# A change to a kernel

A Trainium2 kernel in Tile for eight cores. Each change is traced through the code before it is run; then its result is given, and at the end why.

## The inputs

From the reference program:

~~~python
D_MODEL = 1024
BATCH = 1
SEQ = 1024
DEPTH = 1
CTX_LEN = 256
GRID_W = 64
D_MIX = D_MODEL
D_CONV = D_MIX // 2
D_RWKV = D_MIX - D_CONV
RWKV_HEAD = 64
RWKV_HEADS = D_RWKV // RWKV_HEAD
W_LORA = 64
A_LORA = 64
G_LORA = 128
N_DIR = 2
D_FF = ((8 * D_MODEL // 3 + 127) // 128) * 128
PROJ = 3 * D_CONV + 3 * D_RWKV + W_LORA + A_LORA + G_LORA
RMS_EPS = 1e-6
GN_EPS = 64e-5
DECAY_SCALE = math.exp(-0.5)
kernel_name = "hybrid_conv_rwkv7_convffn_dit"
_drawn_inputs = setup_float32
def setup_float32(seed: int = 0) -> dict:
    key = jax.random.key(0)
    ks = jax.random.split(key, 32)
    L, D = DEPTH, D_MODEL
    def nrm(k, shape, s):
        return jax.random.normal(k, shape, jnp.float32) * s
    return {
        "x": nrm(ks[0], (BATCH, SEQ, D), 1.0),
        "c": nrm(ks[1], (BATCH, D), 1.0),
        "ctx": nrm(ks[2], (BATCH, CTX_LEN, D), 1.0),
        "c_ctx": nrm(ks[3], (D,), 1.0),
        "ada_w": nrm(ks[4], (L, D, 6 * D), 0.5 * D ** -0.5),
        "ada_b": nrm(ks[5], (L, 6 * D), 0.01),
        "norm1_g": 1.0 + nrm(ks[6], (L, D), 0.1),
        "norm2_g": 1.0 + nrm(ks[7], (L, D), 0.1),
        "w_in": nrm(ks[8], (L, D, PROJ), D ** -0.5),
        "conv_a_w": nrm(ks[9], (L, 3, D_CONV), 3 ** -0.5),
        "rw_w0": nrm(ks[10], (L, N_DIR, D_RWKV), 0.5),
        "rw_w_up": nrm(ks[11], (L, N_DIR, W_LORA, D_RWKV), 0.5 * W_LORA ** -0.5),
        "rw_a0": nrm(ks[12], (L, N_DIR, D_RWKV), 0.5),
        "rw_a_up": nrm(ks[13], (L, N_DIR, A_LORA, D_RWKV), 0.5 * A_LORA ** -0.5),
        "rw_k_k": 0.85 + nrm(ks[14], (L, D_RWKV), 0.05),
        "rw_k_a": 1.0 + nrm(ks[15], (L, D_RWKV), 0.05),
        "rw_r_k": nrm(ks[16], (L, RWKV_HEADS, RWKV_HEAD), 0.1),
        "rw_g_up": nrm(ks[17], (L, G_LORA, D_RWKV), G_LORA ** -0.5),
        "rw_ln_g": 1.0 + nrm(ks[18], (L, D_RWKV), 0.1),
        "rw_ln_b": nrm(ks[19], (L, D_RWKV), 0.01),
        "w_out": nrm(ks[20], (L, D_MIX, D), D_MIX ** -0.5),
        "ffn_w_up": nrm(ks[21], (L, D, 2 * D_FF), D ** -0.5),
        "ffn_conv_w": nrm(ks[22], (L, 3, 3, D_FF), 1.0 / 3.0),
        "ffn_conv_b": nrm(ks[23], (L, D_FF), 0.01),
        "ffn_w_down": nrm(ks[24], (L, D_FF, D), D_FF ** -0.5),
        "final_g": 1.0 + nrm(ks[25], (D,), 0.1),
    }
def setup_float32(seed=0):
    import zlib
    import numpy as np
    out = dict(_drawn_inputs(seed))
    spreads = {}
    factors = {'ctx': 8.0,
     'c_ctx': 8.0,
     'ada_b': 3.781,
     'rw_w0': 2.974,
     'rw_w_up': 7.774,
     'rw_k_k': 56.182,
     'rw_k_a': 8.0,
     'rw_ln_g': 5.422,
     'rw_ln_b': 58.955,
     'ffn_conv_b': 33.278}
    for name, (base, spread) in spreads.items():
        noise = np.random.default_rng([zlib.crc32(name.encode()), seed]).standard_normal(out[name].shape)
        drawn = base * np.exp(spread * noise) if base else spread * noise
        out[name] = __import__('jax').numpy.asarray(drawn.astype(out[name].dtype))
    for name, factor in factors.items():
        out[name] = (out[name] * factor).astype(out[name].dtype)
    return out
def setup_inputs():
    return {k: jnp.asarray(v).astype(jnp.bfloat16) for k, v in setup_float32(0).items()}
~~~

## The kernel

This version passes the check below. Parts that the changes do not touch are left out, as marked.

~~~python
import numpy as np
import ml_dtypes
import concourse.bass as bass
import concourse.tile as tile
from concourse.libnrt import PhysicalAddress, get_dma_mask_from_physical, logical_to_physical_core_id
from concourse import mybir
from concourse.kernels.custom_comms.mesh import tile_mesh_allgather_device, tile_mesh_alltoall_device
AX = ("core_a", "core_b", "hbm")
BF = mybir.dt.bfloat16
F32 = mybir.dt.float32
AF = mybir.ActivationFunctionType
OP = mybir.AluOpType
X = mybir.AxisListType.X
GROUPS = [list(range(8))]
C = float(np.exp(-0.5))
NT = 10
FF = 352
FT = [(0, 128), (128, 128), (256, 96)]
def input_shard_spec():
    s = (None, None, AX)
    return {
        "ada_w": s, "ada_b": (None, AX), "conv_a_w": s,
        "rw_w0": s, "rw_w_up": (None, None, None, AX), "rw_a0": s, "rw_a_up": (None, None, None, AX),
        "rw_k_k": (None, AX), "rw_k_a": (None, AX), "rw_r_k": (None, AX, None), "rw_g_up": s,
        "rw_ln_g": (None, AX), "rw_ln_b": (None, AX),
        "ffn_conv_w": (None, None, None, AX), "ffn_conv_b": (None, AX),
    }
# ... lines 28 to 32 left out
    def put(name, a):
        where[name] = (sum(p.shape[1] for p in parts), a.shape[1])
        parts.append(a.astype(np.float32))
# ... lines 36 to 52 left out
def kernel(tc, ins, outs):
    nc = tc.nc
    V, A, P, G, SP = nc.vector, nc.scalar, nc.tensor, nc.gpsimd, nc.sync
# ... lines 56 to 59 left out
    def act(o, i, func=AF.Identity, bias=0.0, scale=1.0, **kw):
        A.activation(out=o, in_=i, func=func, bias=bias, scale=scale, **kw)
    from contextlib import ExitStack
    es = ExitStack()
    pp = es.enter_context(tc.tile_pool(name="pp", bufs=1))
    ps = es.enter_context(tc.psum_pool(name="ps", bufs=5))
    pscan = es.enter_context(tc.psum_pool(name="pscan", bufs=1))
    pacc = es.enter_context(tc.psum_pool(name="pacc", bufs=2))
    cst = pp.tile([128, cst_np.shape[1]], BF, name="cst")
    def K(name):
        o, n = where[name]
        return cst[:, o:o + n]
    def psum(shape, dt=F32, name="ps"):
        return ps.tile(shape, dt, name=name, tag="ps")
    ET = mybir.EngineType
    esB = ExitStack()
    pB = esB.enter_context(tc.tile_pool(name="pB", bufs=1))
    esA = ExitStack()
    pA = esA.enter_context(tc.tile_pool(name="pA", bufs=1))
    esX = ExitStack()
    pX = esX.enter_context(tc.tile_pool(name="pX", bufs=1))
    mhalf = pp.tile([128, 16], F32, name="mhalf")
    def rsqrt(o, i, n):
        return G.tensor_tensor(out=o, in0=i, in1=mhalf[:, 0:n], op=OP.pow)
    front = tc.manual_schedule(engines={ET.Pool, ET.DVE, ET.Activation, ET.SP, ET.PE})
    front.__enter__()
    crow = pX.tile([32, 128], BF, name="crow")
    A.dma_start(out=crow[0:8, :], in_=ins["c"][0, :].rearrange("(k p) -> k p", p=128))
    A.dma_start(out=crow[8:16, :], in_=ins["c_ctx"][:].rearrange("(k p) -> k p", p=128))
    A.dma_start(out=cst[:, 0:256], in_=cst_dram[:, 0:256])
    A.dma_start(out=crow[16:24, :], in_=ins["norm1_g"][0, :].rearrange("(k p) -> k p", p=128))
    A.dma_start(out=crow[24:32, :], in_=ins["norm2_g"][0, :].rearrange("(k p) -> k p", p=128))
    aw = pX.tile([128, 8, 768], BF, name="aw")
# ... lines 93 to 95 left out
    ab = pX.tile([128, 768], BF, name="ab")
    V.memset(ab[:], 0.0)
    A.dma_start(out=ab[0:1, :], in_=ins["ada_b"][0:1, :])
    xr = []
    def load_x(t):
        xt = pX.tile([128, 1024], BF, name=f"xt{t}")
        src = ins["ctx"][0, t * 128:(t + 1) * 128, :] if t < 2 else ins["x"][0, (t - 2) * 128:(t - 1) * 128, :]
        xr.append(xt)
        return SP.dma_start(out=xt[:], in_=src)
# ... lines 105 to 107 left out
    wup = pp.tile([128, 128], BF, name="wup")
    aup = pp.tile([128, 128], BF, name="aup")
    w0row = pp.tile([128, 128], BF, name="w0row")
# ... lines 111 to 113 left out
    up = pB.tile([128, 1026], BF, name="up")
    G.memset(up[:, 0:1], 0.0)
    G.memset(up[:, 1025:1026], 0.0)
    AR = pB.tile([128, 2, 1280], BF, name="AR")
    pc = psum([128, 32], BF, name="pc")
    P.transpose(pc[:], crow[:], K("ident")[0:32, 0:32])
    sg0 = pX.tile([128, 16], F32, name="sg0")
    act(sg0[:], pc[:, 0:16], AF.Tanh, scale=0.5)
    ct = pp.tile([128, 32], BF, name="ct")
    V.tensor_copy(out=ct[:], in_=pc[:])
    n1, n2 = ct[:, 16:24], ct[:, 24:32]
    sc2 = pX.tile([128, 2, 8], BF, name="sc2")
    chalf = pX.tile([128, 16], F32, name="chalf")
    V.tensor_scalar(out=chalf[:], in0=pc[:, 0:16], scalar1=0.5, scalar2=None, op0=OP.mult)
    V.scalar_tensor_tensor(out=sc2[:].rearrange("p v k -> p (v k)"), in0=sg0[:], scalar=1.0, in1=chalf[:], op0=OP.add, op1=OP.mult)
# ... lines 129 to 134 left out
    mc = pp.tile([128, 12], F32, name="mc")
    mall = pp.tile([128, 8, 12], F32, name="mall")
    mcol = mall[:].rearrange("p r (j v) -> p (r j) v", v=2)
    s1 = pp.tile([128, 8, 2], F32, name="s1")
    s2 = pp.tile([128, 8], F32, name="s2")
    V.tensor_copy(out=mc[:], in_=pmc[:].rearrange("p j v -> p (j v)"))
    tile_mesh_allgather_device(tc, mall[:], mc[:], "R p f -> S p R f", replica_groups=GROUPS)
    sent = pp.tile([128, 1], F32, name="sent")
    sent_i = G.memset(sent[:], 0.0)
    gate_i = load_x(6)
    tc.add_manual_dep(gate_i.ins, sent_i.ins.name, mybir.DependencyInfo(mybir.DependencyClass.Sync, mybir.DependencyReason.DATA), reason="exchange first")
    for t in range(7, 10):
        load_x(t)
    win = pA.tile([128, 8, 640], BF, name="win")
    wsrc = ins["w_in"][0, :, :].rearrange("(k p) c -> p k c", p=128)
    def load_w(j, blk):
        SP.dma_start(out=win[:, :, j * 64:(j + 1) * 64], in_=wsrc[:, :, bass.ds(pid * 64 + blk * 512, 64)])
# ... lines 152 to 154 left out
    def dup(name, src):
        t = pp.tile([128, 1], BF, name=name)
        for h in (0, 1):
            SP.dma_start(out=t[h * 64:(h + 1) * 64, :], in_=src)
        return t
    a0 = pp.tile([128, 1], BF, name="a0")
# ... lines 161 to 172 left out
    gup = pp.tile([128, 64], BF, name="gup")
    SP.dma_start(out=gup[:], in_=ins["rw_g_up"][0, :, :])
    lng = pp.tile([128, 64], BF, name="lng")
    lnb = pp.tile([128, 64], BF, name="lnb")
    SP.dma_start(out=lng[:], in_=ins["rw_ln_g"][0:1, :].to_broadcast([128, 64]))
    SP.dma_start(out=lnb[:], in_=ins["rw_ln_b"][0:1, :].to_broadcast([128, 64]))
    cw = pp.tile([128, 3], BF, name="cw")
    SP.dma_start(out=cw[64:128, :], in_=ins["conv_a_w"][0, :, :].rearrange("k c -> c k"))
    fcw = pp.tile([128, 3, 9], BF, name="fcw")
    fcb = pp.tile([128, 3], BF, name="fcb")
# ... lines 183 to 185 left out
    wo = pp.tile([128, 8, 1024], BF, name="wo")
# ... lines 187 to 189 left out
    wf = pp.tile([128, 8, 704], BF, name="wf")
# ... lines 191 to 193 left out
    xo = pp.tile([128, 1024], BF, name="xo")
    SP.dma_start(out=xo[:], in_=ins["x"][0, bass.ds(pid * 128, 128), :])
    fg = pp.tile([128, 1024], BF, name="fg")
    SP.dma_start(out=fg[:], in_=ins["final_g"][:].unsqueeze(0).to_broadcast([128, 1024]))
    h_t = pA.tile([128, 8, 1280], BF, name="h_t")
    ta = pA.tile([128, 1280], BF, name="ta")
    kkr = pA.tile([128, 1280], BF, name="kkr")
    sq = pA.tile([128, 1280], BF, name="sq")
    k2 = pB.tile([128, 1280], BF, name="k2")
    vcx = pB.tile([128, 1280], BF, name="vcx")
    r2 = pB.tile([128, 1280], BF, name="r2")
    ss = pp.tile([128, 16], F32, name="ss")
    rs = pp.tile([128, 16], F32, name="rs")
    V.memset(ss[:], 1.0)
    CH = [(0, 256), (256, 512), (768, 512)]
    TG = [(0, 2), (2, 4), (6, 4)]
    fl = lambda t_: t_[:].rearrange("p a b -> p (a b)")
    lo, hi = slice(0, 64), slice(64, 128)
    def square(t):
        if t in (3, 6):
            junk = pX.tile([128, 1024], BF, name="junkv", tag="junkv")
            V.scalar_tensor_tensor(out=junk[:], in0=xr[t][:], scalar=1.0, in1=xr[t][:], op0=OP.mult, op1=OP.mult, accum_out=ss[:, t:t + 1])
        else:
            junk = pX.tile([128, 1024], BF, name="junk", tag="junk")
            act(junk[:], xr[t][:], AF.Square, accum_out=ss[:, t:t + 1])
    def roots(t0, n=2):
        V.tensor_scalar(out=rs[:, t0:t0 + n], in0=ss[:, t0:t0 + n], scalar1=1.0 / 1024, scalar2=1e-6, op0=OP.mult, op1=OP.add)
        rsqrt(rs[:, t0:t0 + n], rs[:, t0:t0 + n], n)
    xns = {}
    def scale(t0):
        for t in (t0, t0 + 1):
            xns[t] = pX.tile([128, 1024], BF, name="xn", tag="xn", bufs=4)
            V.tensor_scalar(out=xns[t][:], in0=xr[t][:], scalar1=rs[:, t:t + 1], scalar2=None, op0=OP.mult)
    def turn(t0, bnk, per, i0):
        for t in (t0, t0 + 1):
            i = i0 + t - t0
            for k in range(8):
                P.transpose(bnk[k // per][:, k % per, i * 128:(i + 1) * 128], xns[t][:, k * 128:(k + 1) * 128], K("ident"))
    def modulate(bnk, per, o, n, a, ks, on_act):
        for k in ks:
            hv, pv_ = h_t[:, k, o:o + n], bnk[k // per][:, k % per, :]
            if k in on_act:
                act(hv, pv_, AF.Identity, scale=s1[:, k, a:a + 1], bias=mcol[:, k, a:a + 1])
            else:
                V.tensor_scalar(out=hv, in0=pv_, scalar1=s1[:, k, a:a + 1], scalar2=mcol[:, k, a:a + 1], op0=OP.mult, op1=OP.add)
    def bank(pool, tag, per, n):
        return pool.tile([128, per, n], BF, name="pt", tag=tag)
    def proj(col, ch, pool=None, ks=range(8), p=None):
        o, n = ch
        if p is None:
            p = pool.tile([128, n], F32, name="pj", tag="pS") if pool else psum([128, n], name="pj")
        for k in ks:
            P.matmul(p[:], lhsT=win[:, k, col * 128:(col + 1) * 128], rhs=h_t[:, k, o:o + n], start=k == 0, stop=k == 7)
        return p
    def proj_wa(ch):
        cs = slice(ch[0], ch[0] + ch[1])
        p = proj(3, ch)
        act(ta[lo, cs], p[lo, :], AF.Tanh)
        V.tensor_copy(out=ta[hi, cs], in_=p[hi, :])
    def proj_rk(ch):
        cs = slice(ch[0], ch[0] + ch[1])
        p = proj(0, ch)
        A.copy(out=k2[hi, cs], in_=p[hi, :])
        V.tensor_copy(out=k2[lo, cs], in_=p[hi, :])
        if ch[0]:
            A.copy(out=r2[lo, cs], in_=p[lo, :])
        def rest(late=False):
            V.tensor_scalar(out=kkr[:, cs], in0=k2[:, cs], scalar1=kk_w[:], scalar2=None, op0=OP.mult)
            V.tensor_tensor(out=sq[:, cs], in0=kkr[:, cs], in1=kkr[:, cs], op=OP.mult)
            r2_ = lambda: V.tensor_copy(out=r2[hi, cs], in_=p[lo, :])
            if ch[0]:
                r2_()
        return rest
    def proj_v(ch):
        p = proj(1, ch)
        A.copy(out=vcx[:, ch[0]:ch[0] + ch[1]], in_=p[:])
    for t in (0, 1, 2, 4, 5, 7, 8, 9):
        square(t)
# ... lines 272 to 278 left out
        V.scalar_tensor_tensor(out=s1[:, :, a], in0=mcol[:, 8:16, a], scalar=1.0, in1=n1, op0=OP.add, op1=OP.mult)
    scale(2)
    b1 = [bank(ps, "ps", 2, 512) for _ in range(3)] + [bank(pscan, "pS", 2, 512)]
    turn(2, b1, 2, 0)
    modulate(b0, 4, 0, 256, 1, range(3), ())
# ... lines 284 to 288 left out
    roots(6)
    proj_wa(CH[0])
    scale(6)
    b2 = [bank(pacc, "acc", 4, 256) for _ in range(2)]
    modulate(b1, 2, 256, 512, 0, range(8), (4, 5, 6, 7))
    roots(8)
    keys0 = proj_rk(CH[0])
    turn(6, b2, 4, 0)
    scale(8)
    proj_v(CH[0])
    modulate(b2, 4, 768, 256, 0, range(8), (4, 5, 6, 7))
    proj_wa(CH[1])
    keys1 = proj_rk(CH[1])
    b3 = [bank(ps, "ps", 4, 256) for _ in range(2)]
    turn(8, b3, 4, 0)
    modulate(b3, 4, 1024, 256, 0, range(8), (5, 6, 7))
    keys0()
    keys1()
    proj_v(CH[1])
    V.scalar_tensor_tensor(out=s2[:], in0=mcol[:, 32:40, 0], scalar=1.0, in1=n2, op0=OP.add, op1=OP.mult)
    bm = pB.tile([128, NT, 2, 2, 64], BF, name="bm")
    vm = pB.tile([128, NT, 2, 64], BF, name="vm")
    T = pB.tile([128, 2, NT, 128], BF, name="T")
    rkp = pB.tile([128, 1024], BF, name="rkp")
# ... lines 313 to 317 left out
        G.tensor_copy(out=T[:, d], in_=K("ident").unsqueeze(1).to_broadcast([128, NT, 128]))
    gdr = nc.dram_tensor("gate_rows", [2, 1024], F32)
    gb = []
    for i in (0, 1):
        SP.dma_start(out=gdr[i, :].rearrange("(k p) -> p k", p=128), in_=mcol[:, 16 + 24 * i:24 + 24 * i, 0])
        g = pp.tile([128, 1024], F32, name=f"gb{i}")
        SP.dma_start(out=g[:], in_=gdr[i:i + 1, :].to_broadcast([128, 1024]))
        gb.append(g)
    esX.close()
    esE = ExitStack()
    pE = esE.enter_context(tc.tile_pool(name="pE", bufs=1, reuse_waits="tile"))
    fd = pp.tile([128, 1, 9, 128], BF, name="fd")
    gp = pp.tile([128, 3, 18, 66], BF, name="gp")
    ac = [pp.tile([128, 8, 128], BF, name=f"ac{j}") for j in range(3)]
    fcw32 = pp.tile([128, 3, 9], F32, name="fcw32")
    cb = pB.tile([128, 1024], BF, name="cb")
    gs = pB.tile([128, 1024], BF, name="gs")
    be = pB.tile([128, 1280], BF, name="be")
    ka = pB.tile([128, 1280], BF, name="ka")
    vt = pB.tile([128, NT, 64], BF, name="vt")
    dst = pB.tile([128, 20], F32, name="dst")
    aT = pE.tile([128, 1280], BF, name="aT")
    sgt = pE.tile([128, NT, 128], BF, name="sgt")
    kkn = pE.tile([128, 1280], BF, name="kkn")
    kss = pE.tile([128, NT], F32, name="kss")
    krs = pE.tile([128, NT], F32, name="krs")
    dg = pE.tile([128, NT, 128], BF, name="dg")
    ei = pE.tile([128, NT, 128], BF, name="ei")
    ee = pE.tile([128, NT, 128], BF, name="ee")
    ev = pE.tile([128, NT, 128], BF, name="ev")
    t1 = pE.tile([128, 1280], BF, name="t1")
    t2 = pE.tile([128, 1280], BF, name="t2")
    omk = pE.tile([128, 1], F32, name="omk")
    kaf = pE.tile([128, 1], F32, name="kaf")
    def decay_in(i):
# ... lines 353 to 358 left out
        halve(i, sgt[:, t0:t0 + tn, :], p[:])
        o, n = CH[i]
        p = psum([128, n], name="pa")
        P.matmul(p[:], lhsT=aup[:], rhs=ta[:, o:o + n], start=True, stop=True)
        act(p[:], p[:], AF.Tanh, bias=a0h[:], scale=0.5)
        if i == 1:
            return lambda: halve(i, aT[:, o:o + n], p[:])
        halve(i, aT[:, o:o + n], p[:])
    def halve(i, o, t_):
        if i != 1:
            act(o, t_, AF.Identity, scale=0.5, bias=half[:])
        else:
            V.tensor_scalar(out=o, in0=t_, scalar1=0.5, scalar2=0.5, op0=OP.mult, op1=OP.add)
    def decay_out(t0):
        p = psum([128, 2, 256], name="pcum")
        for i in (0, 1):
            for d in (0, 1):
                P.matmul(p[d * 64:(d + 1) * 64, i, :], lhsT=sgt[:, t0 + i, d * 64:(d + 1) * 64],
                         rhs=K("tri")[:, d * 256:(d + 1) * 256], start=True, stop=True)
        act(ee[:, t0:t0 + 2, :], p[:, :, 128:256], AF.Exp, scale=-C)
        act(ev[:, t0:t0 + 2, :], p[:, :, 0:128], AF.Exp, scale=C)
        act(ei[:, t0:t0 + 2, :], p[:, :, 0:128], AF.Exp, scale=-C)
    def norms_in(t0, tn):
        r = slice(t0, t0 + tn)
        pss = psum([128, tn], name="pss")
        for t in range(t0, t0 + tn):
            P.matmul(pss[:, t - t0:t - t0 + 1], lhsT=sq[:, t * 128:(t + 1) * 128], rhs=K("half")[:, 0:1], start=True, stop=True)
        V.tensor_scalar(out=kss[:, r], in0=pss[:], scalar1=1e-24, scalar2=None, op0=OP.max)
        rsqrt(krs[:, r], kss[:, r], tn)
    def norms_dg(t0, tn):
        for t in range(t0, t0 + tn):
            V.tensor_scalar(out=dg[:, t, :], in0=K("ident"), scalar1=krs[:, t:t + 1], scalar2=None, op0=OP.mult)
    def norms_out(t0, tn, late=False):
        p = psum([128, tn, 128], name="pkn")
        P.matmul(p[:], lhsT=K("ones"), rhs=dg[:, t0:t0 + tn, :], start=True, stop=True)
        cs = slice(t0 * 128, (t0 + tn) * 128)
        f = lambda: V.tensor_tensor(out=kkn[:, cs], in0=kkr[:, cs], in1=p[:].rearrange("p a b -> p (a b)"), op=OP.mult)
        if late:
            return f
        f()
    def proj_conv(ch, p, ks=range(4, 8)):
        o, n = ch
        proj(2, ch, None, ks, p)
        A.copy(out=cb[hi, o - 256:o - 256 + n], in_=p[lo, :])
        return lambda: V.tensor_tensor(out=up[hi, o - 255:o - 255 + n], in0=p[hi, :], in1=vcx[hi, o:o + n], op=OP.mult)
    def alpha_beta(a, b):
        cs = slice(a, b)
        V.tensor_tensor(out=AR[:, 0, cs], in0=kkn[:, cs], in1=fl(ee)[:, cs], op=OP.mult)
        V.tensor_tensor(out=be[:, cs], in0=t2[:, cs], in1=fl(ev)[:, cs], op=OP.mult)
    def rho(a, b):
        V.tensor_tensor(out=AR[:, 1, a:b], in0=r2[:, a:b], in1=fl(ei)[:, a:b], op=OP.mult)
    def values():
        pv = psum([128, NT, 64], BF, name="pv")
        for t in range(NT):
            P.transpose(pv[:, t, :], vcx[lo, t * 128:(t + 1) * 128], K("ident")[0:64, 0:64])
        A.copy(out=vt[:], in_=pv[:])
    a0h = pE.tile([128, 1], F32, name="a0h")
    half = pp.tile([128, 1], F32, name="half")
    V.tensor_scalar(out=a0h[:], in0=a0[:], scalar1=0.5, scalar2=None, op0=OP.mult)
    G.memset(half[:], 0.5)
    V.tensor_scalar(out=omk[:], in0=ka_w[:], scalar1=-1.0, scalar2=1.0, op0=OP.mult, op1=OP.add)
    V.tensor_copy(out=kaf[:], in_=ka_w[:])
# ... lines 421 to 424 left out
    decay_out(0)
    proj_wa(CH[2])
    late_a()
    decay_out(2)
# ... lines 429 to 431 left out
    V.tensor_tensor(out=t2[:, 0:768], in0=kkn[:, 0:768], in1=aT[:, 0:768], op=OP.mult)
    alpha_beta(0, 768)
    keys2 = proj_rk(CH[2])
    G.tensor_scalar(out=t1[:, 0:768], in0=aT[:, 0:768], scalar1=kaf[:], scalar2=omk[:], op0=OP.mult, op1=OP.add)
    G.tensor_tensor(out=t1[:, 0:768], in0=t1[:, 0:768], in1=k2[:, 0:768], op=OP.mult)
    decay_in(2)
    def warm(n):
        p = psum([128, 512], name="pw")
        for _ in range(n):
            P.matmul(p[:], lhsT=K("zero"), rhs=cst[:, 0:512], start=True, stop=True)
    def bwd(ap, t0):
        hi_ = 3 if t0 < 2 else 23 - 2 * t0
        return ap[:, hi_:(hi_ - 4 if hi_ > 3 else None):-1]
    eic = ei[:].rearrange("p a (c i) -> p (a c) i", i=64)
    def proj_g(ch, ks, p=None):
        o, n = ch
        p = proj(4, ch, None, ks, p)
        if ks[-1] == 7:
            act(p[:], p[:], AF.Tanh, scale=0.5)
            act(gs[:, o - 256:o - 256 + n], p[:], AF.Identity, scale=0.5, bias=half[:])
        return p
    esD = ExitStack()
    pD = esD.enter_context(tc.tile_pool(name="pD", bufs=1, reuse_waits="tile", side="right"))
    def acc(shape, dt=F32, name="acc"):
        return pacc.tile(shape, dt, name=name, tag="acc")
    ORD = [4, 5, 6, 7, 3, 8, 2, 9]
    pos = {t: i for i, t in enumerate(ORD)}
    bc = lambda a, n=8: a.unsqueeze(2).to_broadcast([128, n, 64])
    bl = lambda a: a.unsqueeze(1).to_broadcast([128, 8, 64])
    TT = pD.tile([128, 2, NT, 128], BF, name="TT")
    pmx = pD.tile([128, NT, 2, 4, 128], BF, name="pmx")
    rhsA = pB.tile([128, 2, NT, 128], BF, name="rhsA")
    kt = pB.tile([128, 2, NT, 128], BF, name="kt")
# ... lines 465 to 472 left out
        def mask():
            o = pmx[:, t0:t0 + n, j].rearrange("p t (q d) c -> p t q d c", d=2)[:, :, q0:q1, d, :]
            m = K(f"mask{j}").rearrange("p (q d c) -> p q d c", q=2, d=2)[:, q0:q1, d, :]
            V.tensor_tensor(out=o, in0=p[:], in1=m.unsqueeze(1).to_broadcast([128, n, nq, 128]), op=OP.mult)
        return mask
    def unit_diag(t0, tn, d=slice(0, 2)):
        o = pmx[:, t0:t0 + tn, 0, d, :]
        V.tensor_tensor(out=o, in0=o, in1=K("ident").unsqueeze(1).unsqueeze(1).to_broadcast([128, tn, d.stop - d.start, 128]), op=OP.add)
    def first_t(t0, tn, d=slice(0, 2)):
        V.tensor_tensor(out=TT[:, d, t0:t0 + tn, :].rearrange("p d t c -> p t d c"), in0=pmx[:, t0:t0 + tn, 0, d, :],
                        in1=K("pair").unsqueeze(1).unsqueeze(1).to_broadcast([128, tn, d.stop - d.start, 128]), op=OP.mult)
    def alpha_tokens(t0):
        p = psum([128, 2, 128], BF, name="ptA")
        for i in (0, 1):
            P.transpose(p[:, i, :], AR[:, 0, (t0 + i) * 128:(t0 + i + 1) * 128], K("ident"))
        A.copy(out=rhsA[:, :, t0:t0 + 2, 0:64], in_=p[:].rearrange("p t (d c) -> p d t c", d=2))
    def akv(t0):
        p = psum([128, 2, 2, 64], name="pLV")
        for i in (0, 1):
            for d in (0, 1):
                P.matmul(p[:, d, i, :], lhsT=pmx[:, t0 + i, 1, d, :], rhs=vt[:, t0 + i, :], start=True, stop=True)
        A.copy(out=rhsA[:, :, t0:t0 + 2, 64:128], in_=p[:])
    def key_tokens(t0):
        p = psum([128, 2, 2, 128], BF, name="ptK")
        for i in (0, 1):
            P.transpose(p[:, 0, i, :], ka[:, (t0 + i) * 128:(t0 + i + 1) * 128], K("ident"))
            P.transpose(p[:, 1, i, :], be[:, (t0 + i) * 128:(t0 + i + 1) * 128], K("ident"))
        A.copy(out=kt[:, :, t0:t0 + 2, :], in_=p[:])
        for c, r in enumerate((lo, hi)):
            G.tensor_copy(out=bm[r, t0:t0 + 2, c], in_=kt[r, 1, t0:t0 + 2].rearrange("p t (d c) -> p t d c", d=2))
    WN = {4: 0, 6: 0}
    UNITS = [(0, 0, 6), (1, 0, 6), (0, 6, 4), (1, 6, 4)]
    class Level:
        def __init__(self, n):
            self.n, self.W, self.y = n, {}, {}
        def half(self, ap, h):
            return ap.rearrange("p (b h n) -> p b h n", h=2, n=self.n)[:, :, h, :]
        def halfg(self, ap, h):
            return ap.rearrange("p g (b h n) -> p g b h n", h=2, n=self.n)[:, :, :, h, :]
        def comp(self, ap):
            return ap.rearrange("p g (b n) -> p g b n", n=self.n)
        def one(self, ap):
            return ap.rearrange("p (b n) -> p b n", n=self.n)
        def prepare(self, u):
            d, p0, tn = UNITS[u]
            k = 2 * (WN[tn] % 4)
            WN[tn] += 1
            if tn == 6:
                w = gp[:].rearrange("p a b c -> p (a b c)")[:, k * 384:k * 384 + 768]
            else:
                w = ac[k // 4][:].rearrange("p a b -> p (a b)")[:, k % 4 * 256:k % 4 * 256 + 512]
            w = w.rearrange("p (t c) -> p t c", t=tn)
            G.tensor_copy(out=self.halfg(w, 1 - d), in_=self.half(K("ident"), 1 - d).unsqueeze(1).to_broadcast([128, tn, 64 // self.n, self.n]))
            self.W[u] = w
        def correct(self, u):
            d, p0, tn = UNITS[u]
            n = self.n
            pY = psum([128, tn, 64], name="pY")
            for i in range(tn):
                P.matmul(self.one(pY[:, i, :]), lhsT=pmx[:, p0 + i, 0, d, :], rhs=self.half(T[:, d, p0 + i, :], d), start=True, stop=True)
            m = self.one(K(f"lev{n}_{d}")).unsqueeze(1).to_broadcast([128, tn, 64 // n, n])
            V.tensor_tensor(out=self.halfg(self.W[u], d), in0=self.comp(pY[:]), in1=m, op=OP.mult)
        def apply(self, u):
            d, p0, tn = UNITS[u]
            W = self.W[u]
            if self.n < 32:
                pT = psum([128, tn, 64], name="pT")
                for i in range(tn):
                    P.matmul(self.one(pT[:, i, :]), lhsT=TT[:, d, p0 + i, :], rhs=self.half(W[:, i, :], d), start=True, stop=True)
                A.copy(out=self.halfg(T[:, d, p0:p0 + tn], d), in_=self.comp(pT[:]))
            pq = psum([128, tn, 64], name="pTT")
            for i in range(tn):
                P.matmul(self.one(pq[:, i, :]), lhsT=W[:, i, :], rhs=self.half(TT[:, d, p0 + i, :], 1 - d), start=True, stop=True)
            o = self.halfg(TT[:, d, p0:p0 + tn], 1 - d)
            if u == 7:
                V.tensor_copy(out=o, in_=self.comp(pq[:]))
            else:
                A.copy(out=o, in_=self.comp(pq[:]))
    rkh = pD.tile([128, 1], BF, name="rkh")
    cd = fd[:, 0, 0:3, 0:64]
    def bonus_gate():
        pgt = psum([128, 8, 64], name="pgate")
        pb = pscan.tile([128, 8], F32, name="pbon", tag="pS")
        for t in range(2, NT):
            ts_ = slice((t - 2) * 128, (t - 1) * 128)
            P.matmul(pb[:, pos[t]:pos[t] + 1], lhsT=rkp[:, ts_], rhs=rkh[:], start=True, stop=True)
            P.matmul(pgt[:, pos[t], :], lhsT=gs[:, ts_], rhs=gup[:], start=True, stop=True)
        A.copy(out=bon[:], in_=pb[:])
        A.copy(out=gt[:], in_=pgt[:])
    def bonus_gate_late():
        G.tensor_tensor(out=lg[:], in0=gt[:], in1=bl(lng[:]), op=OP.mult)
        for q, ts_ in ((slice(0, 4), slice(4, 8)), (slice(4, 6), slice(3, 9, 5)), (slice(6, 8), slice(2, 10, 7))):
            G.tensor_tensor(out=bg[:, q, :], in0=vt[:, ts_, :], in1=bc(bon[:, q], q.stop - q.start), op=OP.mult)
        G.tensor_tensor(out=bg[:], in0=bg[:], in1=bl(lnb[:]), op=OP.add)
        G.tensor_tensor(out=bg[:], in0=bg[:], in1=gt[:], op=OP.mult)
    def conv(h):
        p = acc([128, 512], name="pcv")
        for k in range(3):
            P.matmul(p[64:128, :], lhsT=cd[64:128, k, :], rhs=up[64:128, h * 512 + k:h * 512 + k + 512], start=k == 0, stop=k == 2)
        return lambda: V.tensor_tensor(out=Y[64:128, h * 4:(h + 1) * 4, :].rearrange("p a b -> p (a b)"), in0=p[64:128, :], in1=cb[64:128, h * 512:(h + 1) * 512], op=OP.mult)
    def first(u):
        d, p0, tn = UNITS[u]
        l1 = Level(1)
        p = psum([128, tn, 64], name="pT")
        for i in range(tn):
            P.matmul(l1.one(p[:, i, :]), lhsT=TT[:, d, p0 + i, :], rhs=l1.half(K("ident"), d), start=True, stop=True)
        A.copy(out=l1.halfg(T[:, d, p0:p0 + tn], d), in_=l1.comp(p[:]))
    levels = [Level(n) for n in (2, 4, 8, 16, 32)]
    STEPS = [(0, 0), (0, 1), (1, 0), (1, 1)]
# ... lines 582 to 584 left out
    def step(what, g):
        li, u = STEPS[g]
        getattr(levels[li], what)(u)
    m0 = [products(0, 0, 0, 4, 0, 1, psum), products(0, 0, 4, 2, 0, 1, acc), products(0, 1, 0, 4, 0, 1, psum), products(0, 1, 4, 2, 0, 1, acc)]
    keys2()
    cv1 = proj(2, CH[1], pscan, range(4))
    m0[0]()
    norms_in(6, 4)
    for u in range(2):
        levels[0].prepare(u)
    proj_v(CH[2])
    m0[1]()
    unit_diag(0, 6, slice(0, 1))
# ... lines 598 to 609 left out
    G.tensor_scalar(out=t1[:, 768:], in0=aT[:, 768:], scalar1=kaf[:], scalar2=omk[:], op0=OP.mult, op1=OP.add)
    V.tensor_tensor(out=t2[:, 768:], in0=kkn[:, 768:], in1=aT[:, 768:], op=OP.mult)
    alpha_beta(768, 1280)
    first(1)
    conv_up = [proj_conv(CH[1], cv1)]
    levels[0].correct(0)
    levels[0].correct(1)
    m1 = [products(0, d, 6, 4, 0, 1, acc) for d in (0, 1)]
    g1 = proj_g(CH[1], range(4))
    step("prepare", 2)
    step("prepare", 3)
# ... lines 621 to 628 left out
    values()
    proj_g(CH[1], range(4, 8), g1)
    for g in (4, 5):
        step("prepare", g)
    G.tensor_tensor(out=t1[:, 768:], in0=t1[:, 768:], in1=k2[:, 768:], op=OP.mult)
    G.tensor_tensor(out=ka[:, 0:768], in0=t1[:, 0:768], in1=fl(ev)[:, 0:768], op=OP.mult)
    G.tensor_tensor(out=ka[:, 768:], in0=t1[:, 768:], in1=fl(ev)[:, 768:], op=OP.mult)
    G.tensor_copy(out=dst[lo, :], in_=eic[lo, :, 63])
    G.tensor_copy(out=dst[hi, 3::-1], in_=eic[hi, 0:4, 0])
    G.tensor_copy(out=dst[hi, 19:3:-1], in_=eic[hi, 4:20, 0])
    rho(256, 1280)
    conv_up[0]()
    cv2 = proj(2, CH[2], pscan, range(2))
    first(2)
    first(3)
    G.tensor_copy(out=vm[lo, :, 0, :], in_=vt[lo])
    G.tensor_copy(out=vm[hi, :, 1, :], in_=vt[hi])
    for k in range(3):
        G.tensor_scalar(out=cd[64:128, k, :], in0=K("ident")[64:128, 64:128], scalar1=cw[64:128, k:k + 1], scalar2=None, op0=OP.mult)
    esE.close()
    def solve(t0):
        p = psum([128, 2, 2, 2, 64], name="pG")
        for i in (0, 1):
            for d in (0, 1):
                P.matmul(p[:, i, :, d, :], lhsT=TT[:, d, t0 + i, :], rhs=rhsA[:, d, t0 + i, :], start=True, stop=True)
        o, i_ = ng[:, t0:t0 + 2, :], p[:].rearrange("p i a d c -> p i (a d c)")
        if t0 == 2:
            V.tensor_scalar(out=o, in0=i_, scalar1=-1.0, scalar2=None, op0=OP.mult)
        else:
            act(o, i_, AF.Identity, scale=-1.0)
    def map_m(t0):
        p = psum([128, 4, 2, 64], name="pM")
        P.matmul(p[:].rearrange("p a b c -> p a (b c)"), lhsT=K("ident"), rhs=K("ident").unsqueeze(1).to_broadcast([128, 4, 128]), start=True, stop=False)
        for i in (0, 1):
            P.matmul(p[:, 2 * i:2 * i + 2].rearrange("p a b c -> p (a b c)"), lhsT=ng[:, t0 + i, 0:128], rhs=bm[:, t0 + i].rearrange("p a b c -> p (a b c)"), start=False, stop=i == 1)
        def fwd():
            A.copy(out=ms[0:64, 2 * t0:2 * t0 + 4, 0:64], in_=p[0:64, :, 0, :])
        def rev():
            A.copy(out=bwd(ms[64:128], t0)[:, :, 64:128], in_=p[64:128, :, 1, :])
        return fwd, rev
    def map_u(t0):
        p = psum([128, 2, 4, 64], name="pU")
        for i in (0, 1):
            P.matmul(p[:, :, 2 * i:2 * i + 2, :], lhsT=kt[:, 0, t0 + i, :], rhs=vm[:, t0 + i].unsqueeze(1).to_broadcast([128, 2, 2, 64]), start=i == 0, stop=False)
        for i in (0, 1):
            for ci in (0, 1):
                P.matmul(p[:, :, 2 * i + ci, :], lhsT=bm[:, t0 + i, ci].rearrange("p a b -> p (a b)"), rhs=ng[:, t0 + i, 128:256].rearrange("p (d v) -> p d v", d=2), start=False, stop=i == 1 and ci == 1)
        def fwd():
            V.tensor_tensor(out=us[0:64, 2 * t0:2 * t0 + 4, :], in0=p[0:64, 0], in1=dst[0:64, 2 * t0:2 * t0 + 4].unsqueeze(2).to_broadcast([64, 4, 64]), op=OP.mult)
        def rev():
            V.tensor_tensor(out=bwd(us[64:128], t0), in0=p[64:128, 1], in1=bwd(dst[64:128], t0).unsqueeze(2).to_broadcast([64, 4, 64]), op=OP.mult)
        return fwd, rev
    def chunk_maps(t0):
        for f in map_m(t0) + map_u(t0):
            f()
    fill = [[] for _ in range(20)]
    def one(shape, name):
        return pscan.tile(shape, F32, name=name, tag="pS")
    def pair(j, t0, n):
        q = (1, 2) if j == 0 else (0, 1 if t0 == 0 else 2)
        ms_ = [products(j, d, t0, n, *q, acc) for d in (0, 1)]
        late.extend(ms_)
    late = []
    for i in range(5):
        t0 = 2 * i
        fill[2 * i] += [lambda t0=t0: pair(1, t0, 2)]
        fill[1 + i] += [lambda t0=t0: alpha_tokens(t0)]
        fill[(6, 7, 9, 11, 12)[i]] += [lambda t0=t0: key_tokens(t0)]
        fill[2 * i + 2] += [lambda t0=t0: akv(t0)]
    for k, t0 in enumerate((2, 6)):
        fill[11 + 2 * k] += [lambda t0=t0: pair(0, t0, 4)]
    for h in (0, 1):
        fill[14 + h] += [lambda h=h: late.append(conv(h))]
    g2 = []
    fill[2] += [lambda: proj(2, CH[2], None, range(2, 5), cv2)]
    fill[3] += [lambda: conv_up.append(proj_conv(CH[2], cv2, range(5, 8)))]
    fill[4] += [lambda: conv_up[1](), lambda: g2.append(proj_g(CH[2], range(2)))]
    for i in (5, 6, 7):
        fill[i] += [lambda i=i: proj_g(CH[2], range(2 * i - 8, 2 * i - 6), g2[0])]
    fill[10] += [lambda: V.tensor_tensor(out=rkp[:], in0=r2[:, 256:], in1=k2[:, 256:], op=OP.mult)]
    fill[16] += [bonus_gate]
    fill[17] += [lambda: solve(0), lambda: solve(2)]
    fill[18] += [lambda: solve(4), lambda: chunk_maps(0), bonus_gate_late]
    for g in range(20):
        if g + 4 < 20 and g > 1:
            step("prepare", g + 4)
        if g > 1:
            step("apply", g)
        if 1 < g < 16:
            step("correct", g + 2)
        for f in fill[g]:
            f()
        if g in (16, 17):
            step("correct", g + 2)
        if late:
            late.pop(0)()
        if g == 7:
            esA.close()
            pF = esD.enter_context(tc.tile_pool(name="pF", bufs=1, reuse_waits="tile"))
            ms = pF.tile([128, 20, 128], BF, name="ms")
            rz = pF.tile([128, 8, 2, 2, 128], BF, name="rz")
            bon = pF.tile([128, 8], F32, name="bon")
            gt = pF.tile([128, 8, 64], F32, name="gt")
            lg = pF.tile([128, 8, 64], BF, name="lg")
            bg = pF.tile([128, 8, 64], F32, name="bg")
            Y = pF.tile([128, 8, 128], BF, name="Y")
            ng = pF.tile([128, NT, 256], BF, name="ng")
            us = pF.tile([128, 20, 64], F32, name="us")
            S = pF.tile([128, 20, 64], BF, name="S")
            yg = pF.tile([128, 8, 64], BF, name="yg")
            gst = pF.tile([128, 8, 2], F32, name="gst")
            bst = pF.tile([128, 8, 6], F32, name="bst")
            grs = pF.tile([128, 8], F32, name="grs")
            gnm = pF.tile([128, 8], F32, name="gnm")
            yc = [pF.tile([128, n, 64], F32, name=f"yc{b}") for b, n in enumerate((4, 2, 2))]
# ... lines 744 to 750 left out
    G.tensor_copy(out=fcw32[0:96], in_=fcw[0:96])
    G.tensor_copy(out=fcw32[96:128, 0:2], in_=fcw[96:128, 0:2])
    assert not late
    PAIRS = (0, 2, 8, 4, 6)
    def out_maps(t0):
        p = psum([128, 2, 2, 128], name="pR")
        P.matmul(p[:], lhsT=K("ident"), rhs=AR[:, 1, t0 * 128:(t0 + 2) * 128].rearrange("p (i c) -> p i c", i=2).unsqueeze(2).to_broadcast([128, 2, 2, 128]), start=True, stop=False)
        for i in (0, 1):
            P.matmul(p[:, i], lhsT=ng[:, t0 + i, 0:128], rhs=pmx[:, t0 + i, 0, 2:4, :], start=False, stop=i == 1)
        for d, r in enumerate((lo, hi)):
            for i in (0, 1):
                o_ = rz[r, t0 + i - 2, d].rearrange("p c x -> p (c x)")
                o_ = bass.AP(tensor=o_.tensor, offset=o_.offset, ap=[list(o_.ap[0]), [192, 2], [1, 64]])
                A.copy(out=o_, in_=p[r, i, d, :].rearrange("p (c x) -> p c x", c=2))
    def ytile(t):
        b = 0 if pos[t] < 4 else pos[t] // 2 - 1
        return py[b][:, pos[t] - (0, 4, 6)[b], :]
    def y_local(t):
        o = ytile(t)
        for d in (0, 1):
            P.matmul(o, lhsT=pmx[:, t, 1, 2 + d, :], rhs=vt[:, t, :], start=False, stop=False)
            P.matmul(o, lhsT=pmx[:, t, 0, 2 + d, :], rhs=ng[:, t, 128 + d * 64:192 + d * 64], start=False, stop=False)
    def y_state(t, stop):
        o = ytile(t)
        for ci in (0, 1):
            P.matmul(o, lhsT=rz[:, t - 2, 0, ci, :], rhs=S[:, 2 * t + ci, :], start=False, stop=False)
        for ci in (0, 1):
            P.matmul(o, lhsT=rz[:, t - 2, 1, ci, :], rhs=S[:, 23 - 2 * t - ci, :], start=False, stop=stop and ci == 1)
    def scan(st):
        p = pscan.tile([128, 64], F32, name="pS", tag="pS")
        P.matmul(p[:], lhsT=ms[:, st, :], rhs=S[:, st, :], start=True, stop=True)
        V.scalar_tensor_tensor(out=S[:, st + 1, :], in0=p[:], scalar=dst[:, st:st + 1], in1=us[:, st, :], op0=OP.mult, op1=OP.add)
    GROUPS_T = [(0, 4), (4, 2), (6, 2)]
    SL = [slice(2, 6), slice(1, 7, 5), slice(0, 8, 7)]
    def moments(*qs):
        for q in qs:
            b = 0 if q < 4 else q // 2 - 1
            V.bn_stats(out=bst[:, q, :], in_=py[b][:, q - GROUPS_T[b][0], :])
    def gather(*qs):
        for q in qs:
            V.bn_aggr(out=gst[:, q, :], in_=bst[:, q, :])
    def inverse_std(q0, n=4):
        V.tensor_scalar(out=grs[:, q0:q0 + n], in0=gst[:, q0:q0 + n, 1], scalar1=64e-5, scalar2=None, op0=OP.add)
        rsqrt(grs[:, q0:q0 + n], grs[:, q0:q0 + n], n)
    def normalize():
        V.scalar_tensor_tensor(out=gnm[:, 0:4], in0=gst[:, 0:4, 0], scalar=-1.0, in1=grs[:, 0:4], op0=OP.mult, op1=OP.mult)
        for i in range(4):
            act(yc[0][:, i, :], py[0][:, i, :], AF.Identity, scale=grs[:, i:i + 1], bias=gnm[:, i:i + 1])
            if i % 2:
                G.tensor_tensor(out=yc[0][:, i - 1:i + 1], in0=yc[0][:, i - 1:i + 1], in1=lg[:, i - 1:i + 1], op=OP.mult)
    def center(b):
        for i in (0, 1):
            q = 2 + 2 * b + i
            V.scalar_tensor_tensor(out=yc[b][:, i, :], in0=py[b][:, i, :], scalar=gst[:, q, 0:1], in1=lg[:, q], op0=OP.subtract, op1=OP.mult)
    def scale(b):
        for i in (0, 1):
            q = 2 + 2 * b + i
            V.scalar_tensor_tensor(out=yg[:, q, :], in0=yc[b][:, i, :], scalar=grs[:, q:q + 1], in1=bg[:, q, :], op0=OP.mult, op1=OP.add)
    def place(q0, sl, n=2, eng=None):
        pyt = psum([64, n, 128], BF, name="pyt")
        for i in range(n):
            P.transpose(pyt[:, i, :], yg[:, q0 + i, :], K("ident"))
        if eng is V:
            V.tensor_copy(out=Y[0:64, sl, :], in_=pyt[:])
        else:
            A.copy(out=Y[0:64, sl, :], in_=pyt[:])
    G.memset(ac[2][96:128], 0.0)
    for k in range(9):
        G.tensor_scalar(out=fd[0:96, 0, k, :], in0=K("ident")[0:96, :], scalar1=fcw[0:96, 2, k:k + 1], scalar2=None, op0=OP.mult)
    for f in map_m(2):
        f()
    scan(0)
    solve(8)
    u2 = map_u(2)
    u2[0]()
    scan(1)
    for f in map_m(8)[::-1]:
# ... lines 828 to 849 left out
    py = [pacc.tile([128, 4, 64], F32, name="py", tag="acc"), pacc.tile([128, 2, 64], F32, name="py", tag="acc"), psum([128, 2, 64], name="py2")]
# ... lines 851 to 901 left out
    V.tensor_tensor(out=yg[:, 0:4], in0=yc[0][:], in1=bg[:, 0:4], op=OP.add)
# ... lines 903 to 905 left out
    YR = pp.tile([128, 8, 128], BF, name="YR")
# ... lines 907 to 909 left out
    x1 = pp.tile([128, 1024], F32, name="x1")
    x1b = pp.tile([128, 1024], BF, name="x1b")
    x1s = pp.tile([128, 8], F32, name="x1s")
    jk = pp.tile([128, 256], BF, name="jk")
    PIECES = [(0, 256), (256, 256), (512, 256), (768, 128), (896, 128)]
    def piece_bank(q, n, name):
        pool, tag = ((pacc, "acc"), (pacc, "acc"), (pscan, "pS"), (ps, "ps"), (ps, "ps"))[q]
        return pool.tile([128, n], F32, name=name, tag=tag)
    rt = pp.tile([128, 512], F32, name="rt")
    def residual(col, q, p, g, src, dst_):
        o_ = 256 * (q % 2)
        t_ = rt[:, o_:o_ + dst_.shape[1]]
        V.tensor_tensor(out=t_, in0=p, in1=g, op=OP.mult)
        V.tensor_tensor(out=dst_, in0=t_, in1=src, op=OP.add)
        if q < 3:
            act(jk[:, 0:dst_.shape[1]], dst_, AF.Square, accum_out=x1s[:, q:q + 1])
    def inverse_rms(col):
        r_, last = rs[:, col:col + 1], x1[:, 768:]
        V.tensor_reduce(out=ss[:, col:col + 1], in_=x1s[:, 0:3], axis=X, op=OP.add)
        V.scalar_tensor_tensor(out=rt[:, 256:512], in0=last, scalar=1.0, in1=last, op0=OP.mult, op1=OP.mult, accum_out=x1s[:, 4:5])
        V.tensor_scalar(out=ss[:, col:col + 1], in0=ss[:, col:col + 1], scalar1=1.0 / 1024, scalar2=1e-6, op0=OP.mult, op1=OP.add)
        V.scalar_tensor_tensor(out=r_, in0=x1s[:, 4:5], scalar=1.0 / 1024, in1=ss[:, col:col + 1], op0=OP.mult, op1=OP.add)
        rsqrt(r_, r_, 1)
    for q, (o, n) in enumerate(PIECES):
# ... lines 934 to 937 left out
        if q < 3:
            G.tensor_copy(out=x1b[:, o:o + n], in_=x1[:, o:o + n])
        else:
            A.copy(out=x1b[:, o:o + n], in_=x1[:, o:o + n])
    warm(4)
    esD.close()
    esB.close()
    pC = es.enter_context(tc.tile_pool(name="pC", bufs=1, reuse_waits="tile"))
    wd = pC.tile([128, 8, 3, 1024], BF, name="wd")
    inverse_rms(12)
    xd = pC.tile([128, 128], BF, name="xd2")
    V.tensor_scalar(out=xd[:], in0=K("ident"), scalar1=rs[:, 12:13], scalar2=None, op0=OP.mult)
    h2 = pC.tile([128, 8, 128], BF, name="h2")
    H2 = [pC.tile([128, 8, 2, 128], BF, name=f"H2{i}") for i in range(4)]
# ... lines 952 to 966 left out
    def up_part(p, n, c0, h, ks):
        for k in ks:
            m_i = P.matmul(p[0:n].rearrange("p a b -> p (a b)"), lhsT=wf[:, k, c0:c0 + n], rhs=H2[k // 2][:, 4 * h:4 * h + 4, k % 2, :], start=k == 0, stop=k == 7)
        return m_i
    def bank8(i):
        pool, tag = ((ps, "ps"), (pacc, "acc"), (pscan, "pS"))[i]
        return pool.tile([128, 8, 64], F32, name="pup", tag=tag)
    def gate_out(j, h, p):
        o, n = FT[j]
        return A.copy(out=gp[0:n, j, 1 + 8 * h:9 + 8 * h, 1:65], in_=p[0:n])
    def taps_dve(j, late={}):
        o, n = FT[j]
        ts_ = [pC.tile([128, 8, 64], F32, name="tap", tag="tap", bufs=4) for _ in (0, 1)]
        for i in range(11):
            for h, t in enumerate(ts_):
# ... lines 982 to 986 left out
                if k == 0:
                    V.tensor_scalar(out=t[0:n], in0=src, scalar1=fcw32[0:n, j, 0:1], scalar2=None, op0=OP.mult)
                else:
                    V.scalar_tensor_tensor(out=t[0:n], in0=src, scalar=fcw32[0:n, j, k:k + 1], in1=t[0:n], op0=OP.mult, op1=OP.add)
            for f in late.get(i, ()):
                f()
        return ts_
    def taps_pe(j, h, ks):
        o, n = FT[j]
        p = bank8(0)
        for k in range(ks):
            dy, dx = divmod(k, 3)
            P.matmul(p[0:n], lhsT=fd[0:n, 0, k, 0:n], rhs=gp[0:n, j, dy + 8 * h:dy + 8 * h + 8, dx:dx + 64], start=k == 0, stop=k == ks - 1)
        return p
    def swish(j, h, t):
        o, n = FT[j]
        si = pC.tile([128, 512], BF, name="si", tag="si", bufs=6)
        act(si[0:n], t[0:n].rearrange("p a b -> p (a b)"), AF.Silu, bias=fcb[0:n, j:j + 1])
        return si
    def times(eng, j, h):
        o, n = FT[j]
        eng.tensor_tensor(out=ac[j][0:n, 4 * h:4 * h + 4, :], in0=si[j, h][0:n].rearrange("p (a b) -> p a b", a=4), in1=vs[j, h][0:n], op=OP.mult)
    def send(j):
        n_ = cc.remote_dma_broadcast_einops(acr[j][:], ac[j][:], remote_sem=cc.sems[j], rearrange="R P S F -> S P R F")
        cc.wait_inc(cc.sems[j], n_, acquire=[acr[j][:]])
    acr = [pC.tile([128, 8, 128], BF, name=f"acr{j}") for j in range(3)]
    og = pC.tile([128, 2, 8, 512], BF, name="og")
    for c in (0, 1):
        G.memset(og[:, c, 1:, :], 0.0)
    ALL = range(8)
    pg, pv, vs, si, tp = {}, {}, {}, {}, {}
    def val_out(j, h):
        o, n = FT[j]
        v = pC.tile([128, 4, 128], BF, name="vs", tag="vs", bufs=6)
        A.copy(out=v[0:n].rearrange("p a b -> p (a b)"), in_=pv[j, h][0:n].rearrange("p a b -> p (a b)"))
        vs[j, h] = v
    def gate(j, h, ks):
        o, n = FT[j]
        if (j, h) not in pg:
            pg[j, h] = bank8(0)
        m_i = up_part(pg[j, h], n, o, h, ks)
        if ks[-1] == 7:
            gate_out(j, h, pg[j, h])
        return m_i
    def value(j, h, b):
        o, n = FT[j]
        pv[j, h] = bank8(b)
        up_part(pv[j, h], n, FF + o, h, ALL)
        val_out(j, h)
    def taps_act(j, h, ks, t=None):
        o, n = FT[j]
        if t is None:
            t = pC.tile([128, 8, 64], F32, name="tacc")
        for k in ks:
            dy, dx = divmod(k, 3)
            src = gp[0:n, j, dy + 8 * h:dy + 8 * h + 8, dx:dx + 64]
            q = t if k == 0 else pC.tile([128, 8, 64], F32, name="tprod", tag="tprod", bufs=4)
            act(q[0:n], src, AF.Identity, scale=fcw32[0:n, j, k:k + 1])
            if k:
                G.tensor_tensor(out=t[0:n], in0=t[0:n], in1=q[0:n], op=OP.add)
        return t
# ... lines 1048 to 1050 left out
    HI = range(4, 8)
    m_i = gate(0, 0, HI)
    for jj in (0, 2, 1):
        o, n = FT[jj]
        w_i = SP.dma_start(out=wd[0:n, :, jj, :], in_=ins["ffn_w_down"][0, :, :].rearrange("(r q) c -> q r c", q=FF)[o:o + n])
        tc.add_manual_dep(w_i.ins, m_i.ins.name, mybir.DependencyInfo(mybir.DependencyClass.Sync, mybir.DependencyReason.DATA), reason="behind the exchange")
# ... lines 1057 to 1066 left out
    t21 = pC.tile([128, 8, 64], F32, name="tac1")
# ... lines 1068 to 1081 left out
    si[2, 1] = swish(2, 1, tp[2, 1])
    tp[1, 0], tp[1, 1] = taps_dve(1, {3: (lambda: times(V, 0, 0), lambda: times(V, 0, 1)), 6: (lambda: times(V, 2, 0), lambda: times(V, 2, 1))})
    with tc.collective(replica_groups=GROUPS, shared_outs=[a_[:] for a_ in acr], sems=3, stream="a") as cc:
        send(0)
# ... lines 1086 to 1094 left out
    for q, (o, n) in enumerate(PIECES):
        pd.append(piece_bank(q, n, "pd"))
    xf = pC.tile([128, 1024], F32, name="xf")
    for i, j in enumerate((0, 2, 1)):
# ... lines 1099 to 1107 left out
    V.tensor_tensor(out=xf[:, 768:], in0=x1[:, 768:], in1=fg[:, 768:], op=OP.mult)
# ... lines 1109 to 1112 left out
        V.tensor_scalar(out=og[:, c, 0, 192:512], in0=xf[:, o + 192:o + 512], scalar1=r_, scalar2=None, op0=OP.mult)
    SP.dma_start(out=out[0, 0:128, :].rearrange("p (a c) -> p a c", a=2), in_=og[:, :, 0, :])
    parts = [og[:, c, a:b, :] for c in (0, 1) for a, b in ((1, 4), (4, 8))]
    with tc.collective(replica_groups=GROUPS, shared_outs=parts, sems=4, stream="o") as cc:
        for arm in tc.SwitchCoreId([mybir.EngineType.Pool], n=256):
            rank = arm.logical % 8
            if rank:
# ... lines 1120 to 1122 left out
                for c in (0, 1):
                    cc.remote_dma(og[:, c, rank, :], og[:, c, 0, :], remote_sem=cc.sems[2 * c + rank // 4], pid=pa.pnc, routing_id=pa.rid, dma_engine_mask=mask)
            else:
                cc.wait_entry_barrier(synchronizes=parts)
                for i, part in enumerate(parts):
# ... lines 1128 to 1139 left out
~~~

## The check

Each version is built for the chip and then run in the instruction-level simulator with its race detector on. The run must end, and the outputs must be finite and agree with the reference within bounds. A version can fail by a data race, a semaphore race, a deadlock, NaN or inf, wrong values, a read of memory that it has not written, or a refusal by the build. The simulator fills memory that was never written with NaN and refuses most reads of bytes that still belong to an earlier tile. Tile gives a tile its slot at its first write; tiles of one tag take their slots in the order in which the code first writes them, while other ready work may be reordered; a deadlock over slots is found when the kernel is built.

## Change 1, to the kernel above

~~~diff
--- before.py
+++ after.py
@@ -569,7 +569,7 @@
         p = acc([128, 512], name="pcv")
         for k in range(3):
             P.matmul(p[64:128, :], lhsT=cd[64:128, k, :], rhs=up[64:128, h * 512 + k:h * 512 + k + 512], start=k == 0, stop=k == 2)
-        return lambda: V.tensor_tensor(out=Y[64:128, h * 4:(h + 1) * 4, :].rearrange("p a b -> p (a b)"), in0=p[64:128, :], in1=cb[64:128, h * 512:(h + 1) * 512], op=OP.mult)
+        A.copy(out=Y[64:128, h * 4:(h + 1) * 4, :].rearrange("p a b -> p (a b)"), in_=p[64:128, :])
     def first(u):
         d, p0, tn = UNITS[u]
         l1 = Level(1)
@@ -636,16 +636,12 @@
     G.tensor_copy(out=dst[lo, :], in_=eic[lo, :, 63])
     G.tensor_copy(out=dst[hi, 3::-1], in_=eic[hi, 0:4, 0])
     G.tensor_copy(out=dst[hi, 19:3:-1], in_=eic[hi, 4:20, 0])
-    rho(256, 1280)
-    conv_up[0]()
-    cv2 = proj(2, CH[2], pscan, range(2))
     first(2)
     first(3)
     G.tensor_copy(out=vm[lo, :, 0, :], in_=vt[lo])
     G.tensor_copy(out=vm[hi, :, 1, :], in_=vt[hi])
     for k in range(3):
         G.tensor_scalar(out=cd[64:128, k, :], in0=K("ident")[64:128, 64:128], scalar1=cw[64:128, k:k + 1], scalar2=None, op0=OP.mult)
-    esE.close()
     def solve(t0):
         p = psum([128, 2, 2, 2, 64], name="pG")
         for i in (0, 1):
@@ -698,14 +694,31 @@
     for k, t0 in enumerate((2, 6)):
         fill[11 + 2 * k] += [lambda t0=t0: pair(0, t0, 4)]
     for h in (0, 1):
-        fill[14 + h] += [lambda h=h: late.append(conv(h))]
+        fill[14 + h] += [lambda h=h: conv(h)]
     g2 = []
-    fill[2] += [lambda: proj(2, CH[2], None, range(2, 5), cv2)]
-    fill[3] += [lambda: conv_up.append(proj_conv(CH[2], cv2, range(5, 8)))]
-    fill[4] += [lambda: conv_up[1](), lambda: g2.append(proj_g(CH[2], range(2)))]
-    for i in (5, 6, 7):
-        fill[i] += [lambda i=i: proj_g(CH[2], range(2 * i - 8, 2 * i - 6), g2[0])]
-    fill[10] += [lambda: V.tensor_tensor(out=rkp[:], in0=r2[:, 256:], in1=k2[:, 256:], op=OP.mult)]
+    def cv2(i):
+        if i == 0:
+            g2.append(proj(2, CH[2], pscan, range(3)))
+        elif i == 1:
+            proj(2, CH[2], None, range(3, 6), g2[0])
+        else:
+            conv_up.append(proj_conv(CH[2], g2.pop(), range(6, 8)))
+    def cg2(i):
+        if i == 0:
+            g2.append(proj(4, CH[2], pscan, range(2)))
+        else:
+            proj_g(CH[2], range(2 * i, 2 * i + 2), g2[0])
+        if i == 3:
+            g2.pop()
+    fill[2] += [conv_up[0]]
+    fill[1] += [lambda: rho(256, 768)]
+    fill[4] += [lambda: rho(768, 1280)]
+    for i in range(3):
+        fill[3 + i] += [lambda i=i: cv2(i)]
+    fill[6] += [lambda: conv_up[1]()]
+    for i in range(4):
+        fill[6 + i] += [lambda i=i: cg2(i)]
+    fill[4] += [lambda: G.tensor_tensor(out=rkp[:], in0=r2[:, 256:], in1=k2[:, 256:], op=OP.mult)]
     fill[16] += [bonus_gate]
     fill[17] += [lambda: solve(0), lambda: solve(2)]
     fill[18] += [lambda: solve(4), lambda: chunk_maps(0), bonus_gate_late]
@@ -722,7 +735,8 @@
             step("correct", g + 2)
         if late:
             late.pop(0)()
-        if g == 7:
+        if g == 9:
+            esE.close()
             esA.close()
             pF = esD.enter_context(tc.tile_pool(name="pF", bufs=1, reuse_waits="tile"))
             ms = pF.tile([128, 20, 128], BF, name="ms")
@@ -815,6 +829,9 @@
         else:
             A.copy(out=Y[0:64, sl, :], in_=pyt[:])
     G.memset(ac[2][96:128], 0.0)
+    for h in (0, 1):
+        o_ = Y[64:128, h * 4:(h + 1) * 4, :].rearrange("p a b -> p (a b)")
+        G.tensor_tensor(out=o_, in0=o_, in1=cb[64:128, h * 512:(h + 1) * 512], op=OP.mult)
     for k in range(9):
         G.tensor_scalar(out=fd[0:96, 0, k, :], in0=K("ident")[0:96, :], scalar1=fcw[0:96, 2, k:k + 1], scalar2=None, op0=OP.mult)
     for f in map_m(2):
~~~

### Trace

1. The diff, hunk by hunk.
   - `conv(h)`: the deferred V product of PSUM `p[64:128]` and `cb` becomes an immediate `A.copy` of `p[64:128]` into `Y[64:128]`. It touches tag "acc" (2 slots), `Y`, and one VectorE read.
   - Before the loop, `rho(256, 1280)`, `conv_up[0]()` and the first `cv2` projection leave, and so does `esE.close()`.
   - In the fill tables, `conv` no longer goes into `late`. CH[2] of columns 2 and 4 both go through tag "pS" (1 slot). `rho` is split in two, and `rkp` moves from V at 10 to G at 4.
   - In the loop, pool pE closes together with pA at `g == 9` (it was pA alone at 7), and pF opens there.
   - After `G.memset(ac[2][96:128], 0.0)`, two G products of `Y[64:128]` with `cb` are added, in place.

2. The "acc" slots under the new `conv`. `pair` puts two masks into `late`, and one is popped per trip. The pairs at g=0, 2, 4, 6 and 8 each have both masks gone by the next trip. At 11 the pair pops at 11 and 12; at 13 it pops its first mask at 13. At 14, `conv(0)` needs a slot while the second mask of pair 13 still holds one. The first was freed at 13, so one is free. `A.copy` follows its three matmuls at once, and the end of trip 14 pops the remaining mask. `conv(1)` at 15 therefore finds a slot whose readers are earlier in the code. The masks number 5·2 + 2·2 = 14 and all are popped by g=14, so `assert not late` holds.

3. Does `Y` exist when `conv` writes it? `Y = pF.tile(...)` now runs at the end of trip 9, and the first use is at 14. `bon` and `gt` are used at 16 and `ng` at 17. No printed fill of trips 8 and 9 names a pF tile. The tail of that block (lines 744 to 750) is left out and not judged.

4. Is the split product right in value and legal? Old: `Y = p * cb`. New: `Y = bf16(p)`, then `G.tensor_tensor(out=o_, in0=o_, in1=cb[64:128, h * 512:(h + 1) * 512])`. The shapes are 4·128 = 512 columns against 512. All three operands are SBUF on partitions 64 to 127, so the GpSimd ban on PSUM, which the Trainium skill's PSUM page states, is not met. The PSUM reader is ScalarE, which may read it. The cost is one more bf16 rounding, about 2^-9 relative, in a value that was already stored as bf16.

5. Who writes `cb` first? `proj_conv` writes `cb[hi, o - 256:o - 256 + n]`: columns 0–511 for CH[1] before the loop, and 512–1023 for CH[2] in `cv2(2)` at g=5. Both precede the G product. `place` writes only `Y[0:64]`, so it neither loses nor repeats the product. `Y`'s later use at lines 903 to 909 is left out, but it comes after `place` fills the lower half, well behind the added lines. The in-place read follows the ACT write through Tile's tracked dependency.

6. The single "pS" slot.
   - `cv1` holds it from before the loop. Its A reader ran in `proj_conv(CH[1], cv1)`, and its V reader is now `fill[2] += [conv_up[0]]`.
   - The next tile is `cv2(0)` in `fill[3]`: `proj(2, CH[2], pscan, range(3))`. Its first write comes after that reader. Printed code between them (`first`, `alpha_tokens`, `akv`, `pair`) takes "ps" or "acc".
   - g=4 adds k=3..5 through `g2[0]`. g=5 does `g2.pop()` with k=6,7, the A copy to `cb`, and appends `conv_up[1]`.
   - g=6 runs `conv_up[1]()` first, then `cg2(0)` allocates the slot with k=0,1. `cg2(1)`, `cg2(2)` and `cg2(3)` add 2–3, 4–5 and 6–7 at g=7, 8 and 9. `ks[-1] == 7` triggers the two activations, and then the pop.
   - `pbon` takes the slot at 16, after those activations. Each next holder's first write is behind all accesses of the previous one, so no slot cycle forms, even with the engines held to code order by `manual_schedule`.

7. Are the sums complete? Column 2 sums k = 0–2, 3–5, 6–7; column 4 sums 0–1, 2–3, 4–5, 6–7. That is eight terms each, `start` only at k=0 and `stop` at k=7. The group owns its bank: 512 fp32 is 2 KiB, so no other group's start clears its bits. `g2` is empty between g=5 and `cg2(0)`, so `g2[0]` never names the wrong tile. `conv_up[1]` is looked up inside a lambda at g=6, after its append at 5.

8. `rho` against its readers. Row 1 of `AR` is read where the second group is included: `pair(1, t0, 2)` with q=(0, 2) for t0 ≥ 2.
   - t0=2 at trip 2 needs columns 256–511, and `rho(256, 768)` ran at trip 1.
   - t0=4 at trip 4 needs 512–767, the same call.
   - t0=6 at trip 6 and t0=8 at trip 8 need 768–1279, written at trip 4.
   - t0=0 takes q=(0, 1) only. `products` is partly left out, but the mask's `q0:q1` gives this reading.

   The earlier `products(0, ..., 0, 1, ...)` calls use only the first group, and `pair(0, ...)` starts at 11. Every reader comes later.

9. Pool lifetimes. `rho` reads `ei` from pE at trips 1 and 4, and pE closes at the end of 9. `proj` for column 4 reads `win` and `h_t` from pA up to `cg2(3)` in trip 9, and the close stands after `for f in fill[g]`. The closes go `esE` then `esA`, the reverse of opening on that side; pD lies on `side="right"`. pF then opens with the same pools alive as in the old code, and pD's tiles were all declared while pE was open, so no new space is demanded. Reuse of pA's and pE's bytes waits on tiles whose readers are all earlier.

10. `rkp` on G at trip 4. It reads `r2[:, 256:]` and `k2[:, 256:]`, both pB tiles and bf16 in SBUF, filled by `proj_rk` and the `keys` calls before the loop (partly left out). Its reader `bonus_gate` is at 16. It sits between `prepare` calls on the Pool queue and consumes no output of theirs, so it reads nothing of theirs that a different Q7 core wrote.

11. `conv`'s inputs. `conv(0)` at 14 reads `up` columns 0–513, which include column 513 of CH[2]'s half. `conv_up[1]` wrote 513–1024 at trip 6, and columns 0 and 1025 are memset. `cd` aliases `fd`; the later G writes to `fd[0:96]` stand after the conv matmuls, and the tracked WAR holds them.

12. Weighing: no fault remains on the printed lines. The riskiest new access is the reuse of the lone "pS" slot by `cv2(0)` and `cg2(0)`. It is closed by `fill[2] += [conv_up[0]]` and by `fill[6] += [lambda: conv_up[1]()]` standing ahead of `cg2(0)`. Second is the later opening of pF, closed by `conv` at 14. The forecast is a pass, with residual doubt on the left-out lines.

Verdict before the run: it passes the check (chance of passing: 88 in 100).

### Result

The version passed the check.

## Why change 1 passed

A near version read memory that it had not written, or went out of bounds:

~~~text
concourse.bass_interp.WorkerFailure: Worker process crashed during simulation: 1 (exit code 1), 2 (exit code 1), 3 (exit code 1), 4 (exit code 1), 5 (exit code 1), 6 (exit code 1), 7 (exit code 1), 8 (exit code 1)
Worker 1 raised RuntimeError: Attempt to read data for sbuf tensor AR_156 (id: 21) accessed memory that's partially uninitialized
(The other workers' errors are in this exception's `raised`, and on stderr.)
~~~

From that version to this one:

~~~diff
--- before.py
+++ after.py
@@ -712,5 +712,6 @@
             g2.pop()
     fill[2] += [conv_up[0]]
-    fill[4] += [lambda: rho(256, 1280)]
+    fill[1] += [lambda: rho(256, 768)]
+    fill[4] += [lambda: rho(768, 1280)]
     for i in range(3):
         fill[3 + i] += [lambda i=i: cv2(i)]
~~~

The easiest place to break was row 1 of `AR`. The passing kernel filled it with `rho(256, 1280)` before the loop; the change moves that write inside, among its readers. `pair` is called with `j=1`, and `q = (1, 2) if j == 0 else (0, 1 if t0 == 0 else 2)` takes in the second group from `t0=2` on. Those calls stand at trips 2, 4, 6 and 8 (`fill[2 * i]`), needing columns 256–511, 512–767, 768–1023 and 1024–1279.

`rho(256, 768)` in `fill[1]` precedes trip 2 and covers trip 4 as well. That matters because inside `fill[4]` the pair was appended before `rho(768, 1280)` and so runs ahead of it. The second `rho` is in time for trips 6 and 8.

The near version had only `rho(256, 1280)` in `fill[4]`. Its run reported `AR_156` "partially uninitialized". The message names no instruction; the likely reader is trip 2's pair, whose operand joins row 0, which `alpha_beta` wrote, to row 1, not yet written. The matmul lines of `products`, which would show that operand, are left out; that the diff moves only the `rho` write is what ties the message to row 1.

The deciding rule comes from the code's order and the stated check: a matmul that reads columns of a tile, as `pair` does with `AR`, needs an earlier write of those columns.

On a chip. No chip run of this version is shown, and a pass in the simulator leaves that open.

The trace in hindsight. The forecast was right. Step 8 decided it: it ran the trips 2, 4, 6 and 8 against the two `rho` calls, and the columns recount as stated. Step 12 ranked the "pS" slot and the opening of pF as riskiest, while the near version's run failed on `AR`, which step 8 had already closed. Steps 3, 5, 8 and 10 leaned on lines partly left out; step 6's words on `manual_schedule` rest on an end of that block that is not printed. The pass settles those doubts for this build and simulator run only.

To carry over. When a write is moved from before a loop into per-trip fill lists, list each reader's trip and columns, and check the order of appends within a shared trip, since a reader appended first runs first.
